# A change to a kernel

A Trainium2 kernel in raw Bass. Each change is traced through the code before it is run; then its result is given, and at the end why.

## The inputs

From the reference program:

~~~python
D_MODEL = 1024
BATCH = 1
SEQ = 128
DEPTH = 2
DEC_BATCH = 1
DEC_SEQ = 128
PAST_LEN = 128
GRID_W = 64
N_HEADS = 4
QK_NOPE = 128
QK_ROPE = 64
V_DIM = 128
Q_LORA = 384
KV_LORA = 256
POOL_W = 512
POOL_GROUPS = 4
POOL_WINDOWS = (2, 4, 8, 16)
POOL_CH = POOL_W // POOL_GROUPS
D_MIX = N_HEADS * V_DIM + POOL_W
D_IN = Q_LORA + KV_LORA + QK_ROPE + POOL_W
D_FF = 2816
N_EXPERTS = 8
TOP_K = 2
D_FF_EXPERT = 3584
N_DENSE = (DEPTH + 1) // 2
N_MOE = DEPTH // 2
ROPE_BASE = 10000.0
EPS = 1e-6
Q_BLOCK = 128
kernel_name = "hymba_mla_pool_prefix_dit_step"
_drawn_inputs = setup_inputs
def setup_inputs(seed: int = 0) -> dict:
    key = jax.random.key(seed)
    ks = iter(jax.random.split(key, 32))
    f32 = jnp.float32
    def nrm(shape, fan_in, mult=1.0):
        return jax.random.normal(next(ks), shape, f32) * (mult * fan_in ** -0.5)
    def gain(shape):
        return 1.0 + 0.02 * jax.random.normal(next(ks), shape, f32)
    return {
        "x_prompt": jax.random.normal(next(ks), (BATCH, SEQ, D_MODEL), f32),
        "x_sample": jax.random.normal(next(ks), (DEC_BATCH, DEC_SEQ, D_MODEL), f32),
        "c": jax.random.normal(next(ks), (DEC_BATCH, D_MODEL), f32),
        "cache_ckv": jax.random.normal(next(ks), (DEC_BATCH, DEPTH, PAST_LEN, KV_LORA), f32),
        "cache_kpe": jax.random.normal(next(ks), (DEC_BATCH, DEPTH, PAST_LEN, QK_ROPE), f32),
        "c_ctx": jax.random.normal(next(ks), (D_MODEL,), f32),
        "norm1_g": gain((DEPTH, D_MODEL)),
        "norm2_g": gain((DEPTH, D_MODEL)),
        "w_ada": nrm((DEPTH, D_MODEL, 6 * D_MODEL), D_MODEL, 0.5),
        "b_ada": 0.02 * jax.random.normal(next(ks), (DEPTH, 6 * D_MODEL), f32),
        "w_in": nrm((DEPTH, D_MODEL, D_IN), D_MODEL),
        "q_norm_g": gain((DEPTH, Q_LORA)),
        "kv_norm_g": gain((DEPTH, KV_LORA)),
        "w_uq": nrm((DEPTH, Q_LORA, N_HEADS * (QK_NOPE + QK_ROPE)), Q_LORA),
        "w_ukv": nrm((DEPTH, KV_LORA, N_HEADS * (QK_NOPE + V_DIM)), KV_LORA),
        "w_pool": nrm((DEPTH, POOL_GROUPS, POOL_CH, POOL_CH), POOL_CH),
        "pool_scale": gain((DEPTH, POOL_W)),
        "w_out": nrm((DEPTH, D_MIX, D_MODEL), D_MIX),
        "ffn_w_gate": nrm((N_DENSE, D_MODEL, D_FF), D_MODEL),
        "ffn_w_up": nrm((N_DENSE, D_MODEL, D_FF), D_MODEL),
        "ffn_w_down": nrm((N_DENSE, D_FF, D_MODEL), D_FF),
        "moe_w_router": nrm((N_MOE, D_MODEL, N_EXPERTS), D_MODEL),
        "moe_w_gate": nrm((N_MOE, N_EXPERTS, D_MODEL, D_FF_EXPERT), D_MODEL),
        "moe_w_up": nrm((N_MOE, N_EXPERTS, D_MODEL, D_FF_EXPERT), D_MODEL),
        "moe_w_down": nrm((N_MOE, N_EXPERTS, D_FF_EXPERT, D_MODEL), D_FF_EXPERT),
        "final_norm_g": gain((D_MODEL,)),
    }
def setup_inputs(seed=0):
    import zlib
    import numpy as np
    out = dict(_drawn_inputs(seed))
    spreads = {}
    factors = {'cache_kpe': 3.466,
     'norm1_g': 2.874,
     'norm2_g': 3.145,
     'q_norm_g': 7.433,
     'kv_norm_g': 2.89,
     'pool_scale': 5.742,
     'final_norm_g': 2.796}
    for name, (base, spread) in spreads.items():
        noise = np.random.default_rng([zlib.crc32(name.encode()), seed]).standard_normal(out[name].shape)
        drawn = base * np.exp(spread * noise) if base else spread * noise
        out[name] = __import__('jax').numpy.asarray(drawn.astype(out[name].dtype))
    for name, factor in factors.items():
        out[name] = (out[name] * factor).astype(out[name].dtype)
    return out
~~~

## The kernel

This version passes the check below. Parts that the changes do not touch are left out, as marked.

~~~python
import numpy as np
import concourse.bass as bass
from concourse import mybir
from contextlib import ExitStack
D = 1024
T = 128
DEPTH = 2
PAST = 128
GRID_W = 64
NH = 4
NOPE = 128
ROPE = 64
# ... lines 13 to 19 left out
NE = 8
# ... lines 21 to 23 left out
KD = D // 128
KQ = QL // 128
KK = KL // 128
N2 = 2 * T
# ... lines 28 to 44 left out
C_ID, C_ROT, C_COS, C_SIN, C_TRI, C_IOTA, C_CNT = (128 * i for i in range(7))
# ... lines 46 to 147 left out
def program(nc, ins, consts, y_prompt, y_sample, new_ckv, new_kpe):
# ... lines 149 to 155 left out
    SCALE = float(NOPE + ROPE) ** -0.5
    ctx = ExitStack()
    with ctx:
        place_at = [-(-nc.sbuf_base // 32) * 32]
        def sb(name, *shape, dt=f32):
            t = nc.alloc_sbuf_tensor_at(name, list(shape), dt, offset=place_at[0])
            place_at[0] += -(-4 * int(np.prod(shape[1:])) // 32) * 32
            return t
        def sem(name):
            return ctx.enter_context(nc.semaphore(name))
# ... lines 166 to 169 left out
        xT = sb("xT", 128, KD, N2)
# ... lines 171 to 175 left out
        mod = sb("mod", 128, DEPTH, 48, 2)
        amod = sb("amod", 128, DEPTH, 2, KD, 2)
        mrow = sb("mrow", 4, 2, ADA_COLS)
        rs = sb("rs", 128, N2)
        wr = sb("wr", 128, KD, NE)
        kv_out = sb("kv_out", 128, DEPTH, KL + ROPE)
        stat = sb("stat", 128, 64)
        rt8 = sb("rt8", 128, 2, 8)
        rti = sb("rti", 128, 2, 8, dt=u32)
        oh = sb("oh", 128, 4, 2, NE)
        over = sb("over", 128, 1, dt=i32)
        shared = place_at[0]
        hT = sq
# ... lines 189 to 196 left out
        hx = sb("hx", 128, KD, 2, N2, dt=f32r)
        hid = sb("hid", 128, 2 * NH * 3 * 128)
        arena_at = place_at[0]
        arena = sb("arena", 128, 9216)
# ... lines 201 to 208 left out
        cqT = cut(KQ, N2)
        ckvT = cut(KK, T + T + PAST)
        kpe_raw = cut(N2)
        kpeT = cut(T + T + PAST)
        sqqk = cut(KQ + KK, N2)
        rqk = cut(2, N2)
        qT = cut(NH, N2)
        qpe = cut(2, N2)
        qq = arena[:, at[0] - (NH + 2) * N2:at[0]]
# ... lines 218 to 227 left out
        fx = sb("fx", 128, 2, FC // 128, 2, N2, dt=f32r)
        place_at[0] = shared
        hTm = sb("hTm", 128, 2, EC // 128, 128, dt=f32r)
        xg = sb("xg", 128, 2, KD, 128, dt=f32r)
        ehid = sb("ehid", 128, 2, 2, EC)
        sg, hm = ehid[:, 0], ehid[:, 1]
        h2 = sb("h2", 128, 2, D)
# ... lines 235 to 241 stand in the diff
        in_slot = [sem(f"in_slot{i}") for i in range(SLOTS)]
        high_ready, low_ready, pieces_used, direct_used = (sem(x) for x in ("high_ready", "low_ready", "pieces_used", "direct_used"))
        small_in, x_in, router_in = sem("small_in"), sem("x_in"), sem("router_in")
        ones_set, pads_set = sem("ones_set"), sem("pads_set")
        vecT_done, vecT_ready = sem("vecT_done"), sem("vecT_ready")
# ... lines 247 to 253 stand in the diff
        msqk_ready, rtqk_ready, qkvn_ready, kpe_ready = (sem(x) for x in ("msqk_ready", "rtqk_ready", "qkvn_ready", "kpe_ready"))
        qraw_ready, qpe_rot_done, qpe_ready = (sem(x) for x in ("qraw_ready", "qpe_rot_done", "qpe_ready"))
        k_ready, v_ready, s_done, nmx_ready, p_ready, pn_ready = (sem(x) for x in ("k_ready", "v_ready", "s_done", "nmx_ready", "p_ready", "pn_ready"))
        pT_done, pT_low_ready, pT_high_ready, o_done, oh_ready, ol_ready = (sem(x) for x in ("pT_done", "pT_low_ready", "pT_high_ready", "o_done", "oh_ready", "ol_ready"))
        pool_ready, pooledh_ready, pooledl_ready = (sem(x) for x in ("pool_ready", "pooledh_ready", "pooledl_ready"))
        kv_outT_done, kv_out_ready, stored = (sem(x) for x in ("kv_outT_done", "kv_out_ready", "stored"))
# ... lines 260 to 266 stand in the diff
        gat_done, xgh_ready, xg_ready = sem("gat_done"), sem("xgh_ready"), sem("xg_ready")
        outT_done, y_ready = sem("outT_done"), sem("y_ready")
        dve_step, act_step, pool_step = sem("dve_step"), sem("act_step"), sem("pool_step")
        ident = cst[:, C_ID:C_ID + 128]
        class Steps:
            def __init__(self, eng, semaphore):
                self.eng, self.sem, self.n = eng, semaphore, 0
            def __call__(self, instruction):
                self.n += 1
                instruction.then_inc(self.sem, 1)
                self.eng.wait_ge(self.sem, self.n)
        def slot(n, k, width):
            return ring[:, n % SLOTS, 0:k * width].rearrange("p (k n) -> p k n", k=k)
        def shape_of(kind, j):
            if kind == "in":
                return KD, IN_COLS[j][1] - IN_COLS[j][0]
            return {"ada": (KD // 2, ADA_COLS), "out": (KD, 256), "gate": (KD, FC), "up": (KD, FC), "down": (FC // 128, D)}[kind]
        def raw_piece(n, half):
# ... lines 285 to 289 left out
            if kind == "in" and j == 2 and half:
                return a[:, :, 128:].rearrange("p k (o n) -> p k o n", o=1).to_broadcast([128, KD, 2, ROPE])
            return a[:, :, half * 128:(half + 1) * 128]
        def halves(q, like):
            for t in (high, low):
                a = t[:, q % PIECES, :]
                if len(like.shape) == 4:
                    yield a.rearrange("p (k o n) -> p k o n", k=KD, o=2)
# ... lines 298 to 303 left out
            else:
                eng.wait_ge(low_ready, PIECE0[n + 1])
        def mod_rows_of(m):
# ... lines 307 to 312 stand in the diff
            def by_rows(name):
                return ins[name].rearrange("l (k p) n -> l p k n", p=128)
            w = {x: by_rows(y) for x, y in (("ada", "w_ada"), ("in", "w_in"), ("uq", "w_uq"), ("ukv", "w_ukv"), ("out", "w_out"),
# ... lines 316 to 326 left out
            for n, (kind, l, j) in enumerate(STREAM):
# ... lines 328 to 341 left out
                elif kind == "ada":
                    b, half = divmod(j, 2)
                    sp.dma_start(slot(n, KD // 2, ADA_COLS), w["ada"][l][:, half * (KD // 2):(half + 1) * (KD // 2), b * ADA_COLS:(b + 1) * ADA_COLS]).then_inc(s, 16)
# ... lines 345 to 347 left out
                else:
                    a, b = IN_COLS[j] if kind == "in" else (j * 256, (j + 1) * 256)
                    sp.dma_start(slot(n, KD, b - a), w[kind][l if kind in ("in", "out") else l // 2][:, :, a:b]).then_inc(s, 16)
            def load(e, i):
                what, c, half = expert_item(i)
                s = in_slot[i % SLOTS]
                one = slice(e, e + 1) if isinstance(e, int) else bass.ds(e, 1)
# ... lines 355 to 358 left out
                else:
                    k = KD // 2
                    src = (e_gate if what == "g" else e_up)[one, :, half * k:(half + 1) * k, c * EC:(c + 1) * EC].rearrange("o p k n -> (o p) k n")
                    sp.dma_start(slot(i, k, EC), src).then_inc(s, 16)
            def rest(e, rnd):
                for i in range(SLOTS, E_ITEMS):
                    if i != SLOTS + 1:
                        sp.wait_ge(low_ready, (e + NE * rnd) * E_PIECES + (MP0 + 2 * (max(i, SLOTS + 1) - SLOTS + 1)))
# ... lines 367 to 372 left out
            def experts(rnd):
                with sp.Fori(0, NE - 1) as e:
                    rest(e, rnd)
                    first_of_next(e + 1, e + NE * rnd)
                rest(NE - 1, rnd)
# ... lines 378 to 386 left out
            with sp.If(more > 0):
                first_of_next(0, NE - 1)
# ... lines 389 to 393 left out
            sp.wait_ge(stored, 16 * (2 + 2 * DEPTH))
        @block.gpsimd
        def _(pool):
            step = Steps(pool, pool_step)
# ... lines 398 to 402 left out
            for l in range(DEPTH):
                pool.wait_ge(u_ready, l + 1)
                src = up
                for g, w in enumerate(POOL_WINDOWS):
                    dst = (wa, wb)[g % 2]
                    n = TP - w + 1
                    for gg in range(g, NG):
                        last = nc.gpsimd.tensor_tensor(dst[:, gg, :, 0:n], src[:, gg, :, 0:n], src[:, gg, :, w // 2:w // 2 + n], ALU.add)
                    step(last)
                    cnt = cst[:, C_CNT + g * 128:C_CNT + (g + 1) * 128]
                    for b in range(2):
                        last = nc.gpsimd.tensor_tensor(poolT[:, g, b * T:(b + 1) * T], dst[:, g, b, PAD - w // 2:PAD - w // 2 + T], cnt, ALU.mult)
                    step(last)
                    for b in range(2):
                        last = nc.gpsimd.tensor_tensor(poolT[:, g, b * T:(b + 1) * T], poolT[:, g, b * T:(b + 1) * T], up[:, g, b, PAD:PAD + T], ALU.subtract)
                    if g == NG - 1:
                        last.then_inc(pool_ready, 1)
# ... lines 420 to 425 stand in the diff
            A = nc.scalar.activation
            act.dma_start(xin[:, 0, :], ins["x_prompt"].rearrange("b t d -> (b t) d")).then_inc(x_in, 16)
            act.dma_start(xin[:, 1, :], ins["x_sample"].rearrange("b t d -> (b t) d")).then_inc(x_in, 16)
            act.dma_start(wr[:, :, :], ins["moe_w_router"].rearrange("l (k p) n -> p (l k) n", p=128)).then_inc(router_in, 16)
            split = [0]
            def upto(q_end):
                for q in range(split[0], min(q_end, MP0)):
# ... lines 433 to 439 left out
                    A(next(halves(q, raw)), raw, ACT.Copy).then_inc(high_ready, 1)
# ... lines 441 to 443 left out
            A(silu_f[:, :, :].rearrange("p k c -> p c k"), vecT[:, V_CC:V_CC + 2 * KD].rearrange("p (c k) -> p c k", c=2), ACT.Silu).then_inc(silu_ready, 1)
            act.wait_ge(silu_ready, 1)
            A(silu_c[:, :, 0:2], silu_f[:, :, :], ACT.Copy).then_inc(siluh_ready, 1)
            def norm_a(t):
                act.wait_ge(x_ready, t + 1)
# ... lines 449 to 465 stand in the diff
                if l:
                    upto(PIECE0[ITEM["cache", l, 0]] + AHEAD)
                    norm_a(2 * l)
# ... lines 469 to 471 left out
                norm_b(2 * l)
                upto(end("in", l, 2) + AHEAD)
                act.wait_ge(pieces_used, end("in", l, 2))
                A(cqT[:, 0:2, :], ps[:, 1, :], ACT.Copy)
                A(cqT[:, 2, :], ps[:, 2, 0:N2], ACT.Copy)
                A(kpe_raw, ps[:, 2, N2:2 * N2], ACT.Copy)
                step(A(rqk, ps[:, 3, :], ACT.Copy))
# ... lines 479 to 487 left out
                A(qT[:, 0:2, :], ps[:, 4, :], ACT.Copy)
                A(qT[:, 2:4, :], ps[:, 5, :], ACT.Copy)
                A(qpe, ps[:, 3, :], ACT.Copy).then_inc(qraw_ready, 1)
                act.wait_ge(direct_used, 4 * l + DIRECT_USED["ukv", 0])
                for h, b in enumerate((4, 5, 3, 1)):
                    last = A(kT[:, h, :], ps[:, b, 0:3 * 128], ACT.Copy)
# ... lines 494 to 496 left out
                for h in range(NH):
                    for b, (a, z) in enumerate(((0, T), (T, 3 * T))):
                        last = A(p[:, h, a:z], ps[:, 4 + h, a:z], ACT.Exp, bias=stat[:, 8 + 2 * h + b:9 + 2 * h + b],
                                 scale=SCALE, accum_out=stat[:, 16 + 2 * h + b:17 + 2 * h + b])
# ... lines 501 to 504 left out
                A(pT[:, 0, :], ps[:, 1, 0:3 * 128], ACT.Copy)
                A(pT[:, 1, :], ps[:, 2, 0:3 * 128], ACT.Copy).then_inc(pT_low_ready, 1)
                act.wait_ge(direct_used, 4 * l + DIRECT_USED["pool", 0])
                for g in range(NG):
                    last = A(hx[:, NH + g, 0, :], ps[:, 6 + g // 2, (g % 2) * N2:(g % 2 + 1) * N2], ACT.Copy, scale=vecT[:, V_PS + NG * l + g:V_PS + NG * l + g + 1])
                last.then_inc(pooledh_ready, 1)
                act.wait_ge(o_done, l + 1)
                A(hx[:, 0:2, 0, :], ps[:, 4, :].rearrange("p (h t) -> p h t", h=2), ACT.Copy)
                A(hx[:, 2:4, 0, :], ps[:, 5, :].rearrange("p (h t) -> p h t", h=2), ACT.Copy).then_inc(oh_ready, 1)
# ... lines 514 to 518 left out
                A(kv_out[:, l, :], ps[:, 4, 0:KL + ROPE], ACT.Copy).then_inc(kv_out_ready, 1)
                act.wait_ge(kv_out_ready, l + 1)
                act.dma_start(new_ckv[0, l], kv_out[:, l, 0:KL]).then_inc(stored, 16)
# ... lines 522 to 530 stand in the diff
            for c in range(FSTEPS):
                upto(end("gate", 0, c) + AHEAD)
                act.wait_ge(pieces_used, end("gate", 0, c))
# ... lines 534 to 540 left out
                A(fx[:, c % 2, :, 0, :], fh[:, c % 2, :].rearrange("p (k t) -> p k t", t=N2), ACT.Copy).then_inc(fxh_ready, 1)
# ... lines 542 to 545 left out
            act.wait_ge(h2T_done, 1)
            A(h2[:, 0, 0:512], ps[:, 0, :], ACT.Copy)
            A(h2[:, 0, 512:1024], ps[:, 1, :], ACT.Copy)
            A(h2[:, 1, 0:512], ps[:, 2, :], ACT.Copy)
            A(h2[:, 1, 512:1024], ps[:, 3, :], ACT.Copy).then_inc(h2_ready, 1)
# ... lines 551 to 557 stand in the diff
                    last = A(xg[:, 0, 4 * q:4 * q + 4, :], ps[:, 6 + q, :].rearrange("p (k t) -> p k t", k=4), ACT.Copy)
                last.then_inc(xgh_ready, 1)
            def take_Y():
                A(Y[:, 0:512], ps[:, 4, :], ACT.Copy)
# ... lines 562 to 567 stand in the diff
                    def upto_e(z):
                        for i in range(done[0], min(z, E_PIECES)):
                            n, half = divmod(i, 2)
# ... lines 571 to 574 left out
                            A(high[:, (MP0 + i) % PIECES, :], ring[:, s, half * PIECE:(half + 1) * PIECE], ACT.Copy).then_inc(high_ready, 1)
# ... lines 576 to 579 left out
                    for c in range(ESTEPS + 1):
                        upto_e((piece_g(c) if c < ESTEPS else piece_d(c - 2)) + 4 + AHEAD)
                        if c:
                            act.wait_ge(ehT_done, k * ESTEPS + c)
                            A(hTm[:, 0, :, :], ps[:, 2, :].rearrange("p (r t) -> p r t", t=128), ACT.Copy).then_inc(ehTh_ready, 1)
                        if c < ESTEPS:
                            act.wait_ge(pieces_used, k * E_PIECES + (MP0 + piece_g(c) + 4))
                            act.wait_ge(eh_ready, k * ESTEPS + (c + 1))
                            A(sg[:, c % 2, :], ps[:, 0, :], ACT.Silu).then_inc(esg_ready, 1)
                    upto_e(E_PIECES)
                    take_xg(k + (rnd + 2))
                act.wait_ge(pieces_used, NE * (rnd + 1) * E_PIECES + MP0)
# ... lines 592 to 597 left out
            norm_a(2 * DEPTH)
            act.wait_ge(outT_done, 1)
            for b in range(4):
                A(yout[:, b * 512:(b + 1) * 512], ps[:, 1 + b, :], ACT.Copy).then_inc(y_ready, 1)
        @block.vector
        def _(dve):
            step = Steps(dve, dve_step)
# ... lines 605 to 618 left out
            for b in range(2):
                for q in range(2):
                    last = V.tensor_copy(xT[:, 4 * q:4 * q + 4, b * T:(b + 1) * T], ps[:, 1 + 2 * b + q, :].rearrange("p (k t) -> p k t", k=4))
# ... lines 622 to 625 left out
            def norm_a(t):
                dve.wait_ge(ss_done, t + 1)
                V.tensor_scalar(rs[:, :], ps[:, 0, 0:N2], 1.0 / D, EPS, ALU.mult, ALU.add).then_inc(ms_ready, 1)
                dve.wait_ge(rt_ready, t + 1)
                step(V.reciprocal(rs[:, :], rs[:, :]))
                if t == 2 * DEPTH:
                    for k in range(KD):
# ... lines 633 to 647 stand in the diff
                        x = slice(4 * q, 4 * q + 4)
                        V.tensor_tensor(hx[:, x, 1, :], hT[:, x, :], hx[:, x, 0, :], ALU.subtract).then_inc(hx_ready, 1)
            def take_mod(m):
                l, j = divmod(m, ADA_ITEMS)
                dve.wait_ge(modT_done, m + 1)
                bias = vecT[:, V_BADA + 48 * l + 4 * j:V_BADA + 48 * l + 4 * j + 4].rearrange("p (m o) -> p m o", o=1).to_broadcast([128, 4, 2])
                V.tensor_tensor(mod[:, l, 4 * j:4 * j + 4, :], mod_turned(m).rearrange("p (m c) -> p m c", c=2), bias, ALU.add).then_inc(mod_ready, 1)
            def take_amod(l, i):
                dve.wait_ge(mod_ready, l * ADA_ITEMS + 6 * i + 4)
                sc, vg = ((8, V_N1), (32, V_N2))[i]
# ... lines 658 to 665 stand in the diff
            take_mod(blocks_at("start", 0)[-1])
            take_amod(0, 0)
            def residual(l, i, k, src):
                for b in range(2):
                    x = xT[:, k, b * T:(b + 1) * T]
                    last = V.scalar_tensor_tensor(x, src(k, b), mod[:, l, 24 * i + 16 + k, b:b + 1], x, ALU.mult, ALU.add)
                if k == KD - 1:
                    last.then_inc(x_ready, 1)
                    dve.wait_ge(x_ready, 2 * l + i + 2)
            def mixer(l):
# ... lines 676 to 680 left out
                if l:
                    upto(PIECE0[ITEM["cache", l, 0]] + AHEAD)
                    norm_a(2 * l)
                norm_b(2 * l)
# ... lines 685 to 697 left out
                V.tensor_scalar(sqqk[:, 2, :], ps[:, 1, 0:N2], 1.0 / QL, EPS, ALU.mult, ALU.add)
                V.tensor_scalar(sqqk[:, 3, :], ps[:, 1, N2:2 * N2], 1.0 / KL, EPS, ALU.mult, ALU.add).then_inc(msqk_ready, 1)
                dve.wait_ge(kpe_rot_done, l + 1)
                V.tensor_copy(kpeT[:, 0:T], kpe_raw[:, 0:T])
                V.tensor_tensor(kpeT[:, T:2 * T], kpe_raw[:, T:2 * T], cst[:, C_COS:C_COS + T], ALU.mult)
                step(V.tensor_tensor(rope_t[:, 0, :], ps[:, 2, 0:T], cst[:, C_SIN:C_SIN + T], ALU.mult))
                V.tensor_tensor(kpeT[:, T:2 * T], kpeT[:, T:2 * T], rope_t[:, 0, :], ALU.add).then_inc(kpe_ready, 1)
                dve.wait_ge(rtqk_ready, l + 1)
                step(V.reciprocal(sqqk[:, 0:2, :], sqqk[:, 0:2, :]))
                for m in range(KQ):
                    V.scalar_tensor_tensor(cqT[:, m, :], cqT[:, m, :], vecT[:, V_QG + KQ * l + m:V_QG + KQ * l + m + 1], sqqk[:, 0, :], ALU.mult, ALU.mult)
                for m in range(KK):
                    last = V.scalar_tensor_tensor(ckvT[:, m, 0:N2], rqk[:, m, :], vecT[:, V_KG + KK * l + m:V_KG + KK * l + m + 1], sqqk[:, 1, :], ALU.mult, ALU.mult)
# ... lines 711 to 719 left out
                V.tensor_tensor(q2[:, :, T:], q2[:, :, T:], rope_t, ALU.add).then_inc(qpe_ready, 1)
# ... lines 721 to 729 left out
                V.tensor_scalar(stat[:, 8:16], stat[:, 0:8], -SCALE, None, ALU.mult).then_inc(nmx_ready, 1)
# ... lines 731 to 734 left out
                V.tensor_tensor(p[:, :, T:], p[:, :, T:], ri[:, :, 1:2].to_broadcast([128, NH, 2 * T]), ALU.mult).then_inc(pn_ready, 1)
# ... lines 736 to 771 left out
            for c in range(FSTEPS):
# ... lines 773 to 775 left out
                V.tensor_tensor(fh[:, c % 2, :], fsg[:, c % 2, :], ps[:, 1, :], ALU.mult).then_inc(fh_ready, 1)
                dve.wait_ge(fxh_ready, c + 1)
                dve.wait_ge(fh_ready, c + 1)
                V.tensor_tensor(fx[:, c % 2, :, 1, :], fh[:, c % 2, :].rearrange("p (k t) -> p k t", t=N2), fx[:, c % 2, :, 0, :], ALU.subtract).then_inc(fx_ready, 1)
# ... lines 780 to 787 left out
            for k in range(KD):
                residual(0, 1, k, lambda k, b: ps[:, 2 + k // 2, (k % 2) * N2 + b * T:(k % 2) * N2 + (b + 1) * T])
# ... lines 790 to 792 left out
            lg = stat[:, 32:48].rearrange("p (b e) -> p b e", b=2)
            step(V.tensor_copy(lg, ps[:, 4, 0:16].rearrange("p (b e) -> p b e", b=2)))
            for b in range(2):
                last = V.max(rt8[:, b, :], lg[:, b, :])
            step(last)
            for b in range(2):
                V.max_index(rti[:, b, :], rt8[:, b, :], lg[:, b, :])
            last = V.tensor_tensor(stat[:, 24:26], rt8[:, :, 1], rt8[:, :, 0], ALU.subtract)
            last.then_inc(top2_ready, 1)
            dve.wait_ge(top2_ready, 1)
            step(V.tensor_copy(stat[:, 48:52].rearrange("p (b j) -> p b j", b=2), rti[:, :, 0:2]))
            iota8 = cst[:, C_IOTA:C_IOTA + NE]
            for b in range(2):
                for j in range(2):
                    last = V.tensor_scalar(oh[:, j, b, :], iota8, stat[:, 48 + 2 * b + j:49 + 2 * b + j], None, ALU.is_equal)
            step(last)
            V.tensor_tensor(oh[:, 2, :, :], oh[:, 0, :, :], oh[:, 1, :, :], ALU.add).then_inc(sel_ready, 1)
            dve.wait_ge(e1_ready, 1)
            step(V.tensor_scalar(stat[:, 52:54], stat[:, 26:28], 1.0, None, ALU.add))
            step(V.reciprocal(stat[:, 52:54], stat[:, 52:54]))
            step(V.tensor_tensor(stat[:, 54:56], stat[:, 52:54], stat[:, 26:28], ALU.mult))
            for b in range(2):
                last = V.tensor_scalar(oh[:, 0, b, :], oh[:, 0, b, :], stat[:, 52 + b:53 + b], None, ALU.mult)
            step(last)
            for b in range(2):
                last = V.scalar_tensor_tensor(oh[:, 3, b, :], oh[:, 1, b, :], stat[:, 54 + b:55 + b], oh[:, 0, b, :], ALU.mult, ALU.add)
            step(last)
            dve.wait_ge(rank_done, 1)
            step(V.scalar_tensor_tensor(oh[:, 0, :, :], ps[:, 5, 0:16].rearrange("p (b e) -> p b e", b=2), 1.0, oh[:, 2, :, :], ALU.add, ALU.mult))
            step(V.tensor_scalar(oh[:, 0, :, :], oh[:, 0, :, :], -1.0, None, ALU.add))
# ... lines 823 to 834 stand in the diff
                    V.tensor_scalar(oh[:, 0, :, :], oh[:, 0, :, :], -128.0, None, ALU.add).then_inc(shift_ready, 1)
                    dve.wait_ge(shift_ready, rnd)
# ... lines 837 to 852 stand in the diff
                    x = slice(4 * q, 4 * q + 4)
                    last = V.tensor_tensor(xg[:, 1, x, :], ps[:, 6 + q, :].rearrange("p (k t) -> p k t", k=4), xg[:, 0, x, :], ALU.subtract)
                last.then_inc(xg_ready, 1)
            def add_up(done):
                for r, bank in enumerate(COMBINE_BANKS):
                    dve.wait_ge(cmb_done, done + (r + 1))
                    a = acc[:, 2 * r:2 * r + 2, :]
                    V.tensor_tensor(a, a, ps[:, bank, :].rearrange("p (k t) -> p k t", k=2), ALU.add).then_inc(acc_ready, 1)
# ... lines 861 to 866 stand in the diff
                    def upto_e(z):
                        for i in range(done[0], min(z, E_PIECES)):
                            n, half = divmod(i, 2)
# ... lines 870 to 876 left out
                    for c in range(ESTEPS):
# ... lines 878 to 882 left out
                        dve.wait_ge(esg_ready, k * ESTEPS + (c + 2))
                        V.tensor_tensor(hm[:, c % 2, :], sg[:, c % 2, :], ps[:, 1, :], ALU.mult).then_inc(eh_ready, 1)
                        if c == 0:
                            add_up(k * 4 + 4 * rnd)
# ... lines 887 to 889 left out
                    take_xg(k + (rnd + 2))
                add_up(36 * rnd + 32)
                dve.wait_ge(acc_ready, 36 * (rnd + 1))
# ... lines 893 to 896 left out
            for k in range(KD):
                residual(1, 1, k, lambda k, b: acc[:, k, b * T:(b + 1) * T])
            norm_a(2 * DEPTH)
        @block.tensor
        def _(pe):
            mm = nc.tensor.matmul
# ... lines 903 to 910 left out
            for a, r in ((0, 128), (1, V_B_ROWS)):
                last = nc.tensor.transpose(ps[:, 0, 128 * a:128 * a + r], vrow[0:r, a, :], ident[0:r, 0:r])
            last.then_inc(vecT_done, 1)
            pe.wait_ge(x_in, 32)
            for b in range(2):
                for k in range(KD):
                    last = nc.tensor.transpose(ps[:, 1 + 2 * b + k // 4, (k % 4) * 128:(k % 4 + 1) * 128], xin[:, b, k * 128:(k + 1) * 128], ident)
            last.then_inc(xT_done, 1)
            pe.wait_ge(ones_set, 1)
            def norm(t):
                pe.wait_ge(sq_ready, t + 1)
                if t == 0:
                    pe.wait_ge(vecT_ready, 1)
# ... lines 924 to 930 stand in the diff
                    pe.wait_ge(mrow_ready, m if len(set(ADA_PLACES[ADA_PLACE[m]][1])) == 1 else m - 1)
                for q in range(4):
                    hi, lo = piece(ada_first(m) + q, 2)
                    for i in range(2):
                        for w in (hi, lo):
                            k = 2 * q + i
                            last = mm(mod_rows_of(m), silu_c[:, k, :], w[:, i, :], start=q == 0 and i == 0 and w is hi, stop=q == 3 and i == 1 and w is lo)
                    last.then_inc(pieces_used, 1)
            def turn_mod(m):
# ... lines 940 to 942 left out
                for q in range(4):
                    last = mm(mod_turned(m)[:, 2 * q:2 * q + 2], mrow[:, m % 2, q * 128:(q + 1) * 128], cst[0:4, C_SEL:C_SEL + 2], start=True, stop=True)
# ... lines 945 to 950 stand in the diff
            modulation(blocks_at("start", 0))
            turn_mod(blocks_at("start", 0)[-1])
            def project(out, q, x, waits=None):
                hi, lo = piece(q, KD)
                for k in range(KD):
# ... lines 956 to 958 left out
                    mm(out, hi[:, k, :], xh, start=k == 0, stop=False)
                    mm(out, hi[:, k, :], xl, start=False, stop=False)
                    last = mm(out, lo[:, k, :], xh, start=False, stop=k == KD - 1)
                last.then_inc(pieces_used, 1)
            def half_bank(bank, half):
                return ps[:, bank, half * N2:(half + 1) * N2]
            def direct(out, ws, x):
                for k, w in enumerate(ws):
                    last = mm(out, w, x[:, k, :], start=k == 0, stop=k == len(ws) - 1)
                return last
            def mixer(l):
# ... lines 970 to 974 left out
                for m in range(3):
                    last = nc.tensor.transpose(ps[:, 3, m * 128:(m + 1) * 128], cache[:, m, :], ident)
                last.then_inc(direct_used, 1)
                if l:
                    norm(2 * l)
# ... lines 980 to 988 left out
                for m in range(KQ):
                    mm(ps[:, 1, 0:N2], ones[:, :], sqqk[:, m, :], start=m == 0, stop=m == KQ - 1)
                for m in range(KK):
                    last = mm(ps[:, 1, N2:2 * N2], ones[:, :], sqqk[:, KQ + m, :], start=m == 0, stop=m == KK - 1)
                last.then_inc(ssqk_done, 1)
                rot = cst[:, C_ROT:C_ROT + 128]
                mm(ps[:, 2, 0:T], rot, kpe_raw[:, T:], start=True, stop=True).then_inc(kpe_rot_done, 1)
# ... lines 996 to 1013 left out
                mm(ps[:, 2, 0:N2], rot, q2[:, :, T:], start=True, stop=True).then_inc(qpe_rot_done, 1)
# ... lines 1015 to 1048 left out
                for h in range(NH):
                    o = half_bank(4 + h // 2, h % 2)
                    vh = slice(h * VD, (h + 1) * VD)
                    mm(o[:, 0:T], v[:, 0, vh], pT[:, h, 0:128], start=True, stop=True)
                    mm(o[:, T:], v[:, 1, vh], pT[:, h, 128:256], start=True, stop=False)
                    last = mm(o[:, T:], v[:, 2, vh], pT[:, h, 256:384], start=False, stop=True)
# ... lines 1055 to 1057 left out
                for m in range(KD):
# ... lines 1059 to 1062 left out
                for m in range(KK):
                    nc.tensor.transpose(ps[:, 4, m * 128:(m + 1) * 128], ckvT[:, m, 0:T], ident)
                nc.tensor.transpose(ps[:, 4, KL:KL + ROPE], kpe_raw[0:ROPE, 0:T], ident[0:ROPE, 0:ROPE]).then_inc(kv_outT_done, 1)
                pe.wait_ge(x_ready, 2 * l + 2)
                norm(2 * l + 1)
# ... lines 1068 to 1072 left out
            def ffn_down(c):
                pe.wait_ge(fx_ready, c + 1)
                for k in range(FC // 128):
                    hi, lo = piece(first("down", 0, c) + k, 1)
                    xh, xl = fx[:, c % 2, k, 0, :], fx[:, c % 2, k, 1, :]
                    for m in range(KD):
                        o = half_bank(2 + m // 2, m % 2)
                        a, z = c == 0 and k == 0 and m % 2 == 0, c == FSTEPS - 1 and k == FC // 128 - 1
                        mc = slice(m * 128, (m + 1) * 128)
                        mm(o, hi[:, 0, mc], xh, start=a, stop=False, skip_group_check=True)
                        mm(o, hi[:, 0, mc], xl, start=False, stop=False, skip_group_check=True)
                        last = mm(o, lo[:, 0, mc], xh, start=False, stop=z, skip_group_check=True)
                    last.then_inc(pieces_used, 1)
            for c in range(FSTEPS):
# ... lines 1087 to 1096 left out
                    ffn_down(c - 1)
                    for m in blocks_at("ffn", c - 1):
                        turn_mod(m)
# ... lines 1100 to 1116 stand in the diff
            mm(ps[:, 5, NE:2 * NE], tri, oh[:, 2, 1, :], start=True, stop=False)
            mm(ps[:, 5, NE:2 * NE], ones[:, :], oh[:, 2, 0, :], start=False, stop=True)
            for b in range(2):
                last = mm(ps[:, 5, 2 * NE:3 * NE], ones[:, :], oh[:, 2, b, :], start=b == 0, stop=b == 1)
            last.then_inc(rank_done, 1)
            def gather(e):
                for m in range(KD):
                    for b in range(2):
                        rhs = P[:, e, b, :] if isinstance(e, int) else P[:, bass.ds(e, 1), b, :].rearrange("p o t -> p (o t)")
                        last = mm(ps[:, 6 + m // 4, (m % 4) * 128:(m % 4 + 1) * 128], h2[:, b, m * 128:(m + 1) * 128], rhs, start=b == 0, stop=b == 1)
                last.then_inc(gat_done, 1)
            def combine(e):
                for r, bank in enumerate(COMBINE_BANKS):
                    for q in range(2):
                        m = 2 * r + q
                        rhs = PgT[:, e, :, :] if isinstance(e, int) else PgT[:, bass.ds(e, 1), :, :].rearrange("p o b t -> p (o b) t")
# ... lines 1133 to 1147 stand in the diff
                        pe.wait_ge(low_ready, k * E_PIECES + (MP0 + i + 1))
                        return tuple(t[:, (MP0 + i) % PIECES, :].rearrange("p (k n) -> p k n", k=kk) for t in (high, low))
                    def into_hidden(bank, i):
                        for q in range(4):
                            hi, lo = piece_e(i + q, 2)
                            for j in range(2):
                                kk = 2 * q + j
                                xh, xl = xg[:, 0, kk, :], xg[:, 1, kk, :]
                                mm(ps[:, bank, :], xh, hi[:, j, :], start=kk == 0, stop=False)
                                mm(ps[:, bank, :], xh, lo[:, j, :], start=False, stop=False)
                                last = mm(ps[:, bank, :], xl, hi[:, j, :], start=False, stop=kk == KD - 1)
                            last.then_inc(pieces_used, 1)
                    def turn(c):
                        pe.wait_ge(eh_ready, k * ESTEPS + (c + 3))
                        pe.wait_ge(ehT_ready, k * ESTEPS + (c + 1))
                        for r in range(EC // 128):
                            last = nc.tensor.transpose(ps[:, 2, r * 128:(r + 1) * 128], hm[:, c % 2, r:EC:EC // 128], ident)
                        last.then_inc(ehT_done, 1)
                    def down(c):
                        pe.wait_ge(ehT_ready, k * ESTEPS + (c + 2))
                        for r in range(EC // 128):
# ... lines 1169 to 1171 left out
                            for half in range(2):
                                o, n = ps[:, 4 + half, :], slice(half * 512, (half + 1) * 512)
                                mm(o, xh, hi[:, 0, n], start=a, stop=False)
                                mm(o, xh, lo[:, 0, n], start=False, stop=False)
                                last = mm(o, xl, hi[:, 0, n], start=False, stop=z)
                            last.then_inc(pieces_used, 1)
                    pe.wait_ge(xg_ready, k + (rnd + 1))
                    for c in range(ESTEPS):
                        pe.wait_ge(esg_ready, k * ESTEPS + (c + 1))
                        into_hidden(0, piece_g(c))
                        if c == 1:
                            pe.wait_ge(acc_ready, k * 4 + (4 * rnd + 4))
                        if c:
                            turn(c - 1)
                        pe.wait_ge(eh_ready, k * ESTEPS + (c + 2))
                        into_hidden(1, piece_u(c))
                        if c:
# ... lines 1189 to 1194 stand in the diff
                    gather(e + 1)
                    down(ESTEPS - 1)
                pe.wait_ge(Y_ready, 9 * (rnd + 1))
                pe.wait_ge(xg_ready, 9 * (rnd + 1))
                combine(NE)
            experts(0)
            pe.wait_ge(over_ready, 1)
            more = pe.value_load(over[0:1, 0:1])
# ... lines 1203 to 1209 stand in the diff
            last.then_inc(outT_done, 1)
OVER_LIMIT = 128.0
_INS = ["x_prompt", "x_sample", "c", "cache_ckv", "cache_kpe", "c_ctx", "norm1_g", "norm2_g", "w_ada", "b_ada", "w_in",
        "q_norm_g", "kv_norm_g", "w_uq", "w_ukv", "w_pool", "pool_scale", "w_out", "ffn_w_gate", "ffn_w_up", "ffn_w_down",
        "moe_w_router", "moe_w_gate", "moe_w_up", "moe_w_down", "final_norm_g"]
_OUTS = [(1, T, D), (1, T, D), (1, DEPTH, T, KL), (1, DEPTH, T, ROPE)]
# ... lines 1216 to 1231 left out
~~~

## The check

Each version is built for the chip and then run in the instruction-level simulator with its race detector on. The run must end, and the outputs must be finite and agree with the reference within bounds. A version can fail by a data race, a semaphore race, a deadlock, NaN or inf, wrong values, a read of memory that it has not written, or a refusal by the build. The simulator fills memory that was never written with NaN and refuses most reads of bytes that still belong to an earlier tile.

## Change 1, to the kernel above

~~~diff
--- before.py
+++ after.py
@@ -235,7 +235,7 @@
         P = sb("P", 128, NE + 1, 2, 128)
         PgT = sb("PgT", 128, NE + 1, 2, 128)
         Y = sb("Y", 128, D)
-        Pg = sb("Pg", 128, 2, 128)
+        slot_gates = stat[:, 0:NE]
         yout = h2[:, :, :].rearrange("p b d -> p (b d)")
         acc = sq
         ps = ctx.enter_context(nc.psum_tensor("ps", [128, 8, 512], f32))
@@ -247,7 +247,8 @@
         xT_done, x_ready = sem("xT_done"), sem("x_ready")
         silu_ready, siluh_ready, silul_ready = sem("silu_ready"), sem("siluh_ready"), sem("silul_ready")
         mrow_ready, modT_done, mod_ready, amod_ready = (sem(x) for x in ("mrow_ready", "modT_done", "mod_ready", "amod_ready"))
-        sq_ready, ss_done, ms_ready, rt_ready, h_ready = (sem(x) for x in ("sq_ready", "ss_done", "ms_ready", "rt_ready", "h_ready"))
+        sq_ready, ss_done, ms_ready, rt_ready = (sem(x) for x in ("sq_ready", "ss_done", "ms_ready", "rt_ready"))
+        normed, h_ready, h_last_ready = sem("normed"), sem("h_ready"), sem("h_last_ready")
         hxh_ready, hx_ready = sem("hxh_ready"), sem("hx_ready")
         cacheT_ready = sem("cacheT_ready")
         u_ready, sqqk_ready, ssqk_done, kpe_rot_done = (sem(x) for x in ("u_ready", "sqqk_ready", "ssqk_done", "kpe_rot_done"))
@@ -260,7 +261,8 @@
         fsg_ready, fh_ready, fxh_ready, fx_ready = (sem(x) for x in ("fsg_ready", "fh_ready", "fxh_ready", "fx_ready"))
         h2T_done, h2_ready, logits_done, sel_ready, rank_done = (sem(x) for x in ("h2T_done", "h2_ready", "logits_done", "sel_ready", "rank_done"))
         e1_ready, top2_ready = sem("e1_ready"), sem("top2_ready")
-        Pg_ready, PgT_done, PgT_ready = sem("Pg_ready"), sem("PgT_done"), sem("PgT_ready")
+        P_ready, PT_done, PgT_first_ready, PgT_last_ready = (sem(x) for x in ("P_ready", "PT_done", "PgT_first_ready", "PgT_last_ready"))
+        slot_gates_done, slot_gates_ready = sem("slot_gates_done"), sem("slot_gates_ready")
         moe_zero, over_ready, shift_ready = sem("moe_zero"), sem("over_ready"), sem("shift_ready")
         esg_ready, eh_ready, ehT_done, ehTh_ready, ehT_ready = (sem(x) for x in ("esg_ready", "eh_ready", "ehT_done", "ehTh_ready", "ehT_ready"))
         Y_ready, cmb_done, acc_ready = sem("Y_ready"), sem("cmb_done"), sem("acc_ready")
@@ -307,6 +309,8 @@
             return ps[0:4, ADA_PLACES[ADA_PLACE[m]][1][m % 2], :]
         def mod_turned(m):
             return ps[:, ADA_PLACES[ADA_PLACE[m]][2], 0:8]
+        def turned_places(e):
+            return ps[:, 2 + e // 2, (e % 2) * N2:(e % 2 + 1) * N2].rearrange("p (b t) -> p b t", b=2)
         block = ctx.enter_context(nc.Block())
         @block.sync
         def _(sp):
@@ -420,6 +424,10 @@
                     else:
                         step(last)
                     src = dst
+            pool.wait_ge(h2T_done, 1)
+            nc.gpsimd.memset(P[:, NE, :, :], 0.0)
+            nc.gpsimd.memset(PgT[:, 0, :, :], 0.0)
+            nc.gpsimd.memset(acc[:, :, :], 0.0).then_inc(moe_zero, 1)
         @block.scalar
         def _(act):
             step = Steps(act, act_step)
@@ -449,17 +457,26 @@
                 A(sq[:, :, :], xT[:, :, :], ACT.Square).then_inc(sq_ready, 1)
                 act.wait_ge(ms_ready, t + 1)
                 A(rs[:, :], rs[:, :], ACT.Sqrt).then_inc(rt_ready, 1)
-            def norm_b(t):
-                for q in range(2):
-                    act.wait_ge(h_ready, 2 * t + q + 1)
+            def norm_b(t, halves_too=True):
+                l, i = divmod(t, 2)
+                act.wait_ge(normed, 2 * t + 1)
+                act.wait_ge(amod_ready, t + 1)
+                for k in range(KD // 2, KD):
+                    for b in range(2):
+                        x = hT[:, k, b * T:(b + 1) * T]
+                        last = A(x, x, ACT.Identity, bias=mod[:, l, 24 * i + k, b:b + 1], scale=amod[:, l, i, k, b:b + 1])
+                last.then_inc(h_last_ready, 1)
+                for q in range(2 if halves_too else 0):
+                    act.wait_ge((h_ready, h_last_ready)[q], t + 1)
                     A(hx[:, 4 * q:4 * q + 4, 0, :], hT[:, 4 * q:4 * q + 4, :], ACT.Copy).then_inc(hxh_ready, 1)
             def take_rows(m):
                 act.wait_ge(pieces_used, ada_end(m))
                 if m >= 2:
                     act.wait_ge(modT_done, m - 1)
                 A(mrow[:, m % 2, :], mod_rows_of(m), ACT.Copy).then_inc(mrow_ready, 1)
-            norm_a(0)
             for m in blocks_at("start", 0):
+                if m == 2:
+                    norm_a(0)
                 upto(ada_end(m) + AHEAD)
                 take_rows(m)
             def mixer(l):
@@ -522,9 +539,8 @@
                 act.dma_start(new_kpe[0, l], kv_out[:, l, KL:KL + ROPE]).then_inc(stored, 16)
                 upto(end("out", l, 3) + PIECES)
                 norm_a(2 * l + 1)
+                norm_b(2 * l + 1, l == 0)
                 upto(ada_end(blocks_at("norm2", l)[-1]))
-                if l == 0:
-                    norm_b(1)
                 for m in blocks_at("norm2", l):
                     take_rows(m)
             mixer(0)
@@ -551,7 +567,7 @@
             act.wait_ge(top2_ready, 1)
             A(stat[:, 26:28], stat[:, 24:26], ACT.Exp).then_inc(e1_ready, 1)
             act.wait_ge(e1_ready, 1)
-            A(stat[:, 28:29], stat[:, 0:1], ACT.Copy).then_inc(esg_ready, 1)
+            A(stat[:, 28:29], stat[:, 24:25], ACT.Copy).then_inc(esg_ready, 1)
             def take_xg(n):
                 act.wait_ge(gat_done, n)
                 for q in range(2):
@@ -562,6 +578,11 @@
                 A(Y[:, 512:1024], ps[:, 5, :], ACT.Copy).then_inc(Y_ready, 1)
             def experts(rnd):
                 take_xg(9 * rnd + 1)
+                act.wait_ge(slot_gates_ready, rnd + 1)
+                act.wait_ge(PT_done, rnd + 1)
+                for e in range(NE // 2):
+                    last = A(PgT[:, e + 1, :, :], turned_places(e), ACT.Copy, scale=slot_gates[:, e:e + 1])
+                last.then_inc(PgT_first_ready, 1)
                 with act.Fori(0, NE) as e:
                     k = e + NE * rnd
                     done = [0]
@@ -633,15 +654,17 @@
                         last = V.scalar_tensor_tensor(hT[:, k, :], xT[:, k, :], vecT[:, V_FIN + k:V_FIN + k + 1], rs[:, :], ALU.mult, ALU.mult)
                     last.then_inc(h_ready, 1)
                 else:
-                    step(V.tensor_tensor(hT[:, :, :], xT[:, :, :], rs[:, :].rearrange("p (o t) -> p o t", o=1).to_broadcast([128, KD, N2]), ALU.mult))
+                    for q in (1, 0):
+                        x = slice(4 * q, 4 * q + 4)
+                        V.tensor_tensor(hT[:, x, :], xT[:, x, :], rs[:, :].rearrange("p (o t) -> p o t", o=1).to_broadcast([128, 4, N2]), ALU.mult).then_inc(normed, 1)
+                    dve.wait_ge(normed, 2 * t + 2)
             def norm_b(t, halves_too=True):
                 l, i = divmod(t, 2)
-                for q in range(2):
-                    for k in range(4 * q, 4 * q + 4):
-                        for b in range(2):
-                            x = hT[:, k, b * T:(b + 1) * T]
-                            last = V.tensor_scalar(x, x, amod[:, l, i, k, b:b + 1], mod[:, l, 24 * i + k, b:b + 1], ALU.mult, ALU.add)
-                    last.then_inc(h_ready, 1)
+                for k in range(KD // 2):
+                    for b in range(2):
+                        x = hT[:, k, b * T:(b + 1) * T]
+                        last = V.tensor_scalar(x, x, amod[:, l, i, k, b:b + 1], mod[:, l, 24 * i + k, b:b + 1], ALU.mult, ALU.add)
+                last.then_inc(h_ready, 1)
                 if halves_too:
                     for q in range(2):
                         dve.wait_ge(hxh_ready, 2 * t + q + 1)
@@ -658,8 +681,9 @@
                 g = vecT[:, vg + KD * l:vg + KD * (l + 1)].rearrange("p (m o) -> p m o", o=1).to_broadcast([128, KD, 2])
                 V.scalar_tensor_tensor(amod[:, l, i, :, :], mod[:, l, sc:sc + KD, :], 1.0, g, ALU.add, ALU.mult).then_inc(amod_ready, 1)
                 dve.wait_ge(amod_ready, 2 * l + i + 1)
-            norm_a(0)
             for m in blocks_at("start", 0):
+                if m == 2:
+                    norm_a(0)
                 upto(ada_end(m) + AHEAD)
                 if m:
                     take_mod(m - 1)
@@ -823,12 +847,9 @@
             step(V.reduce_max(stat[:, 56:57], ps[:, 5, 16:16 + NE], AX.X))
             step(V.tensor_scalar(stat[:, 57:58], stat[:, 56:57], OVER_LIMIT, None, ALU.is_gt))
             V.tensor_copy(over[:, :], stat[:, 57:58]).then_inc(over_ready, 1)
-            V.memset(P[:, NE, :, :], 0.0)
-            V.memset(PgT[:, 0, :, :], 0.0)
             V.memset(stat[:, 58:59], 0.0).then_inc(eh_ready, 1)
             V.memset(stat[:, 59:60], 0.0).then_inc(eh_ready, 1)
             V.memset(stat[:, 62:63], 0.0).then_inc(ehT_ready, 1)
-            V.memset(acc[:, :, :], 0.0).then_inc(moe_zero, 1)
             dve.wait_ge(moe_zero, 1)
             def place(rnd):
                 if rnd:
@@ -837,16 +858,16 @@
                 iota = cst[:, C_IOTA:C_IOTA + 128]
                 for e in range(NE):
                     for b in range(2):
-                        V.tensor_scalar(P[:, e, b, :], iota, oh[:, 0, b, e:e + 1], None, ALU.is_equal)
-                    if e or rnd:
-                        dve.wait_ge(PgT_done, e + NE * rnd)
-                        if e:
-                            V.tensor_copy(PgT[:, e, :, :], ps[:, 6, 0:N2].rearrange("p (b t) -> p b t", b=2))
-                    for b in range(2):
-                        last = V.tensor_scalar(Pg[:, b, :], iota, oh[:, 0, b, e:e + 1], oh[:, 3, b, e:e + 1], ALU.is_equal, ALU.mult)
-                    last.then_inc(Pg_ready, 1)
-                dve.wait_ge(PgT_done, NE * (rnd + 1))
-                V.tensor_copy(PgT[:, NE, :, :], ps[:, 6, 0:N2].rearrange("p (b t) -> p b t", b=2)).then_inc(PgT_ready, 1)
+                        last = V.tensor_scalar(P[:, e, b, :], iota, oh[:, 0, b, e:e + 1], None, ALU.is_equal)
+                    last.then_inc(P_ready, 1)
+                dve.wait_ge(slot_gates_done, rnd + 1)
+                V.tensor_copy(slot_gates, ps[:, 0, 0:NE]).then_inc(slot_gates_ready, 1)
+            def take_PT(rnd):
+                dve.wait_ge(slot_gates_ready, rnd + 1)
+                dve.wait_ge(PT_done, rnd + 1)
+                for e in range(NE // 2, NE):
+                    last = V.tensor_scalar(PgT[:, e + 1, :, :], turned_places(e), slot_gates[:, e:e + 1], None, ALU.mult)
+                last.then_inc(PgT_last_ready, 1)
             def take_xg(n):
                 dve.wait_ge(xgh_ready, n)
                 for q in range(2):
@@ -861,6 +882,7 @@
             def experts(rnd):
                 place(rnd)
                 take_xg(9 * rnd + 1)
+                take_PT(rnd)
                 with dve.Fori(0, NE) as e:
                     k = e + NE * rnd
                     done = [0]
@@ -924,7 +946,6 @@
                 for k in range(KD):
                     last = mm(ps[:, 0, 0:N2], ones[:, :], sq[:, k, :], start=k == 0, stop=k == KD - 1)
                 last.then_inc(ss_done, 1)
-            norm(0)
             pe.wait_ge(silul_ready, 1)
             def mod_rows(m):
                 if m >= 2:
@@ -945,6 +966,8 @@
                 last.then_inc(modT_done, 1)
             def modulation(blocks):
                 for m in blocks:
+                    if m == 2:
+                        norm(0)
                     mod_rows(m)
                     if m != blocks[0]:
                         turn_mod(m - 1)
@@ -1100,17 +1123,18 @@
                 modulation(blocks_at("ffn", c))
             ffn_down(FSTEPS - 1)
             mixer(1)
-            pe.wait_ge(h_ready, 2 * 3 + 2)
+            pe.wait_ge(h_ready, 4)
+            pe.wait_ge(h_last_ready, 4)
             pe.wait_ge(router_in, 16)
-            for b in range(2):
-                for k in range(KD):
-                    last = nc.tensor.transpose(ps[:, 2 * b + k // 4, (k % 4) * 128:(k % 4 + 1) * 128], hT[:, k, b * T:(b + 1) * T], ident)
-            last.then_inc(h2T_done, 1)
             pe.wait_ge(kv_out_ready, 2)
             for b in range(2):
                 for k in range(KD):
                     last = mm(ps[:, 4, b * NE:(b + 1) * NE], hT[:, k, b * T:(b + 1) * T], wr[:, k, :], start=k == 0, stop=k == KD - 1)
             last.then_inc(logits_done, 1)
+            for b in range(2):
+                for k in range(KD):
+                    last = nc.tensor.transpose(ps[:, 2 * b + k // 4, (k % 4) * 128:(k % 4 + 1) * 128], hT[:, k, b * T:(b + 1) * T], ident)
+            last.then_inc(h2T_done, 1)
             pe.wait_ge(sel_ready, 1)
             tri = cst[:, C_TRI:C_TRI + 128]
             mm(ps[:, 5, 0:NE], tri, oh[:, 2, 0, :], start=True, stop=True)
@@ -1133,15 +1157,21 @@
                         last = mm(half_bank(bank, q), Y[:, m * 128:(m + 1) * 128], rhs, start=True, stop=True)
                     last.then_inc(cmb_done, 1)
             def experts(rnd):
-                for e in range(NE):
-                    pe.wait_ge(Pg_ready, e + 1 + NE * rnd)
-                    for b in range(2):
-                        last = nc.tensor.transpose(ps[:, 6, b * 128:(b + 1) * 128], Pg[:, b, :], ident)
-                    last.then_inc(PgT_done, 1)
-                pe.wait_ge(PgT_ready, rnd + 1)
                 pe.wait_ge(h2_ready, 1)
                 pe.wait_ge(moe_zero, 1)
+                if rnd:
+                    pe.wait_ge(acc_ready, 36 * rnd)
+                pe.wait_ge(P_ready, NE * rnd + 1)
                 gather(0)
+                pe.wait_ge(P_ready, NE * (rnd + 1))
+                for e in range(NE):
+                    for b in range(2):
+                        last = mm(ps[:, 0, e:e + 1], P[:, e, b, :], oh[:, 3, b, e:e + 1], start=b == 0, stop=b == 1)
+                last.then_inc(slot_gates_done, 1)
+                for e in range(NE):
+                    for b in range(2):
+                        last = nc.tensor.transpose(turned_places(e)[:, b, :], P[:, e, b, :], ident)
+                last.then_inc(PT_done, 1)
                 with pe.Fori(0, NE) as e:
                     k = e + NE * rnd
                     def piece_e(i, kk):
@@ -1189,6 +1219,8 @@
                             down(c - 1)
                         else:
                             pe.wait_ge(Y_ready, k + (rnd + 1))
+                            pe.wait_ge(PgT_first_ready, rnd + 1)
+                            pe.wait_ge(PgT_last_ready, rnd + 1)
                             combine(e)
                     turn(ESTEPS - 1)
                     pe.wait_ge(acc_ready, k * 4 + (4 * rnd + 4))
@@ -1203,7 +1235,7 @@
             with pe.If(more > 0):
                 experts(1)
             norm(2 * DEPTH)
-            pe.wait_ge(h_ready, 2 * 2 * DEPTH + 1)
+            pe.wait_ge(h_ready, 2 * DEPTH + 1)
             for b in range(2):
                 for k in range(KD):
                     last = nc.tensor.transpose(ps[:, 1 + 2 * b + k // 4, (k % 4) * 128:(k % 4 + 1) * 128], hT[:, k, b * T:(b + 1) * T], ident)
~~~

### Trace

1. Hunks in order.
- `Pg` goes and `slot_gates = stat[:, 0:NE]` comes.
- `h_ready` is split into `normed`, `h_ready`, `h_last_ready`. The Pg semaphores become `P_ready`, `PT_done`, `PgT_first_ready`, `PgT_last_ready`, `slot_gates_done/ready`.
- `turned_places(e)` names banks 2 to 5, two experts per bank.
- Pool zeroes `P[:, NE]`, `PgT[:, 0]`, `acc` after `h2T_done`; the DVE memsets go.
- ACT: `norm_b` does chunks 4 to 7 of hT; `norm_a(0)` moves to m == 2; `norm_b(2l+1)` moves before an `upto`; the dummy copy reads stat 24; half of PgT is scaled here.
- DVE: `norm_a` writes hT in two halves; `norm_b` does chunks 0 to 3; `place` is rebuilt; `take_PT` is new.
- PE: `norm(0)` at m == 2; logits before the h2 transposes; gate matmuls in bank 0, transposes in banks 2 to 5; new waits; final `h_ready` count.

2. Norm counts. For t = 0..3, DVE adds 2 to `normed` per norm, upper half first. ACT waits `2*t+1`: 1, 3, 5, 7, each reached by that norm's q = 1 write. Both increments come from one in-order queue. `h_ready` gets 1 per norm, so 4 before routing and 5 after the final norm; PE waits 4 and `2*DEPTH+1` = 5. `h_last_ready` reaches 4. These close.

3. Does ACT read valid mod and amod? It waits `amod_ready >= t+1`, and `take_amod` itself waits `mod_ready` at `l*ADA_ITEMS+6*i+4`, covering shift and scale. ACT touches hT 4..7, DVE 0..3. The `hx` copy of q = 1 waits `h_last_ready`; the DVE subtraction waits `hxh_ready`, counts 2, 4, 6 over t = 0, 1, 2. Closed.

4. Can the moved `norm_a(0)` deadlock? PE: rows 0, rows 1, turn 0, norm(0), rows 2. ACT takes rows 0 and 1, then Square, then waits `ms_ready`. DVE takes mod 0 at m = 1 (met by turn 0), then waits `ss_done`. `take_mod(1)` comes after, met by the turn after rows 2. No cycle, given the start list contains 2; that list is left out.

5. Is bank 0 clear for `norm(0)` there? Before, mod_rows(0) followed norm(0); whether the start places include bank 0 is left out. Mod rows now start before the `sq_ready` wait; do they meet DVE's read of x in banks 1 to 4? PE still waits `silul_ready`; whether its producer follows those copies, and which banks are used, is left out. Nothing printed shows a fault.

6. ACT's `norm_b(2l+1)` now precedes `upto(ada_end(...))`. It needs `normed` and `amod_ready`. For l = 0 the old ACT also waited for DVE's finished norm before `take_rows`, so amod does not depend on the norm2 rows. It could depend on that `upto` only if DVE splits those pieces between its norm_a and take_amod; those DVE lines are left out. This is a residual risk, most of all for l = 1, where ACT formerly did not wait at all.

7. Pool zeroing. `acc = sq = hT`; hT is read by the logits matmuls and the transposes. Logits now come first and `h2T_done` is on the last transpose. The Trainium skill's TensorE page says matmuls complete in program order, so both sets of reads are over. ACT and DVE writes to hT ended before PE's `h_ready` 4 and `h_last_ready` 4. With EC = 512, hTm, xg, ehid, h2 take 1024+2048+2048+2048 = 7168 words, so P starts where arena starts (4096+3072 = 7168); the arena's last printed users are PE transposes of ckvT and kpe_raw, earlier on PE. Readers: PE and DVE both wait `moe_zero`. Closed.

8. `slot_gates` over stat 0..7: old reader `stat[:, 0:1]` on ACT now reads column 24, written before `top2_ready`. DVE's maxima users are over. ACT scales after `slot_gates_ready`; DVE waits on it too. In round 1 PE has already passed both PgT waits of round 0, and DVE follows through `slot_gates_done` 2. Closed.

9. Place and gates. P_ready steps 1..8; PE gathers 0 at 1, then waits 8. Gate of slot s: the sum over tokens of P[t, s] times oh[:, 3, b, e], start at b = 0 and add at b = 1. Groups are sequential in bank 0, so a later `start` clears bits only after the earlier group is complete; its data stay. Transposed P times gate per slot equals the old PgT. Values agree. A one-column moving operand is within the limits.

10. Banks 2 to 5 before the transposes: ACT's h2 reads of 0 to 3 precede `h2_ready`; DVE's reads of 4 (logits) and 5 (ranks, reduce_max) precede `P_ready`. Banks 6 and 7 are apart. In round 1, `acc_ready` 36 = 9 × 4 covers the combine banks, and the old `Y_ready` and `xg_ready` waits cover the rest. Bank 0's gate read by DVE precedes its `xg_ready`, which PE awaits before `into_hidden(0)`.

11. Next writers of 2 to 5: combine at c = 0 follows both PgT waits, and `turn(0)`, `down(0)` come at c = 1. Each of `PgT_first_ready` and `PgT_last_ready` gets 1 per round; the loop wait `rnd+1` is met. DVE's take_xg needs ACT's `xgh_ready`, which is issued before ACT waits for gates; no cycle.

12. Bank pairs: ACT reads banks 2 and 3 (e 0..3), DVE banks 4 and 5. But `combine(0)` needs `Y_ready` 1, so take_Y must run early in ACT's first trip, reading banks 4 and 5. Is it ordered after `take_PT`? Its wait is left out; a pieces_used wait at MP0 would already be met. The PSUM page calls read against read on one bank a collision when simultaneous. Both engines start at `PT_done` or soon after; four DVE reads at about (120+256)/0.96 ≈ 390 ns total 1.6 µs, and ACT's four scaled copies roughly 1.5 µs. DVE is then on bank 5 while ACT would begin bank 4, and reaches bank 5 some half a microsecond later. Overlap looks narrowly avoided, though not by a semaphore. The bytes are only read, so no data changes; Y's values are finite and meet a zero PgT[:, 0].

13. Weighing: no certain fault is found. The riskiest new access by memory is Pool's zeroing of `acc` over hT, closed by moving logits before `last.then_inc(h2T_done, 1)`. What remains is the read-read bank overlap of step 12 and the unseen DVE order of step 6. The forecast is a pass, with a bank conflict as the leading alternative.

Verdict before the run: it passes the check (chance of passing: 73 in 100).

### Result

The version failed with a data race.

~~~text
PsumBankConflict: PSUM bank conflict (core 0): Activation READ(ps) and the earlier DVE READ(ps) both use PSUM bank 4, partitions 0-31, and nothing orders them: the earlier instruction is DVE instruction #476 and engine Activation is only synchronized with DVE instructions through #472.
Prior Instruction I-3767 : DVE TensorScalarPtr out=[dt.float32@PgT_79_set+1536:[[2304, 128], [1, 256]]] in=[dt.float32@ps_set+2304:[[4096, 128], [1, 256]], dt.float32@stat_65_set+5:[[64, 128], [1, 1]]] op0=AluOpType.mult reverse0=False op1=AluOpType.bypass reverse1=False apply_transpose=False is_tensor_scalar_addr=False is_scalar_tensor_tensor=False is_tensor_tensor_scan=False negate_second_output=False 
Current Instruction I-1996 : ACT Activation wait:S[pieces_used]>=R[Activation_tmp_1993] out=[dt.float32@Y_80_set:[[1024, 128], [1, 512]]] in=[dt.float32@ps_set+2048:[[4096, 128], [1, 512]], 0, 1, 0] func=ActivationFunctionType.Copy 
~~~

## Trying a fix

Step 12 found it. DVE #476 is `take_PT` at e = 5: ps offset 2304 in bank 4, stat 5. The Activation read at 2048 is `take_Y`, synchronized only through #472. ACT must wait for `PgT_last_ready`; before its loop covers banks 4 and 5.

~~~diff
--- before.py
+++ after.py
@@ -584,4 +584,5 @@
                     last = A(PgT[:, e + 1, :, :], turned_places(e), ACT.Copy, scale=slot_gates[:, e:e + 1])
                 last.then_inc(PgT_first_ready, 1)
+                act.wait_ge(PgT_last_ready, rnd + 1)
                 with act.Fori(0, NE) as e:
                     k = e + NE * rnd
~~~

`PgT_last_ready` rises on the e = 7 read, so all four DVE reads finish before `take_Y`. DVE needs `xgh_ready` and PE's `PT_done`, neither of which follows the new wait, so no cycle arises. One increment per round meets `rnd + 1`, and later increments follow in DVE order. The remaining risk is a later fault that this one hid, in the expert loop or the final norm; it looks small. Chance of passing: 88 in 100.

The patched version passed the check.

The run bears out that ordering ACT after `take_PT` closes the bank conflict, and it met no deadlock; the patched version was not run on a chip. This cures the fault. The call of `take_Y` in ACT's loop stands in left-out lines; the message prints its read with a wait on `pieces_used` against a register, which fits a call inside the loop and so after the new wait. The wait stands before the loop, so ACT's first-trip work gives up its overlap with DVE's reads. Exchanging the two engines' `range(NE // 2)` and `range(NE // 2, NE)` would likely also serve, since ACT's own queue would then order banks 4 and 5. That exchange was not run.

## Why change 1 failed

The rule, from the message and the PSUM page of the Trainium skill: two engines' accesses to one bank and quadrant must be ordered, reads against reads included.

On a chip an actual overlap raises PSUM_COLLISION and corrupts reads. Whether the timing overlaps is not run. In the passing kernel DVE took the turned places from bank 6, and PE waited `PgT_ready` before `gather(0)`.

The trace in hindsight. Step 12 found the pair and said that no semaphore orders it, then let a duration estimate decide: "Overlap looks narrowly avoided". The check asks for an order, so the step had already met the failure.

The estimate also started DVE and ACT together, though `take_PT` follows `take_xg(9 * rnd + 1)` on DVE, whose two 512-column reads begin only after ACT's `xgh_ready`. DVE may therefore lag.

Its remark "no data changes" does not hold on a chip where the reads overlap: by the PSUM page, colliding readers mostly get wrong data. The zero `PgT[:, 0]` could mask a finite but wrong Y, but not a bad DVE read that fills `PgT[:, 5]` to `PgT[:, 8]`.

Step 13 then wrote "no certain fault is found", though step 12 had left the pair without an order. Step 6's DVE-order worry showed no failure, and the patched version has the same order.

To carry over. When a change adds or moves an engine's access to a PSUM bank, find the accesses of the other engines to the same bank and quadrants before and after it, reads included, and name the chain of semaphores and queue order that orders each pair; an estimate of durations is not an order.
